# A change to a kernel

A Trainium2 kernel in Tile for eight cores. Each change is traced through the code before it is run; then its result is given, and at the end why.

## The inputs

From the reference program:

~~~python
D_MODEL = 1024
BATCH = 1
SEQ = 256
DEPTH = 2
A_WIDTH = D_MODEL // 2
A_GROUPS = 4
A_GROUP_CH = A_WIDTH // A_GROUPS
A_CHUNK = 128
B_HEAD_DIM = 64
B_HEADS = (D_MODEL // 2) // B_HEAD_DIM
B_WIDTH = B_HEADS * B_HEAD_DIM
MOBA_BLOCK = 256
MOBA_TOPK = 3
MOBA_Q_CHUNK = 8
C_HEAD_DIM = 64
C_HEADS = D_MODEL // C_HEAD_DIM
C_WIDTH = C_HEADS * C_HEAD_DIM
DILATED_CONFIGS = ((128, 1), (512, 4), (2048, 16))
DIL_BLOCK = 128
EVEN_IN = 3 * A_WIDTH + 4 * B_WIDTH
EVEN_MIX = A_WIDTH + B_WIDTH
ODD_IN = 4 * C_WIDTH
N_EVEN = (DEPTH + 1) // 2
N_ODD = DEPTH // 2
NORM_EPS = 1e-6
kernel_name = "hybrid_gmlp_moba_dilated_trunk"
_drawn_inputs = setup_float32
def setup_float32(seed: int = 0) -> dict:
    key = jax.random.key(0)
    ks = jax.random.split(key, 11)
    f32 = jnp.float32
    nrm = jax.random.normal
    return {
        "x": nrm(ks[0], (BATCH, SEQ, D_MODEL), f32),
        "norm_g": 1.0 + 0.05 * nrm(ks[1], (DEPTH, D_MODEL), f32),
        "final_norm_g": 1.0 + 0.05 * nrm(ks[2], (D_MODEL,), f32),
        "ab_w_in": nrm(ks[3], (N_EVEN, D_MODEL, EVEN_IN), f32) * D_MODEL ** -0.5,
        "ab_w_out": nrm(ks[4], (N_EVEN, EVEN_MIX, D_MODEL), f32) * EVEN_MIX ** -0.5,
        "gmlp_ln_g": 1.0 + 0.05 * nrm(ks[5], (N_EVEN, A_WIDTH), f32),
        "gmlp_ln_b": 0.02 * nrm(ks[6], (N_EVEN, A_WIDTH), f32),
        "gmlp_w_s": nrm(ks[7], (N_EVEN, A_GROUPS, A_CHUNK, A_CHUNK), f32) * A_CHUNK ** -0.5,
        "gmlp_b_s": 1.0 + 0.1 * nrm(ks[8], (N_EVEN, A_GROUPS, A_CHUNK), f32),
        "c_w_in": nrm(ks[9], (N_ODD, D_MODEL, ODD_IN), f32) * D_MODEL ** -0.5,
        "c_w_out": nrm(ks[10], (N_ODD, C_WIDTH, D_MODEL), f32) * C_WIDTH ** -0.5,
    }
def setup_float32(seed=0):
    import zlib
    import numpy as np
    out = dict(_drawn_inputs(seed))
    spreads = {}
    factors = {'gmlp_ln_g': 6.24, 'gmlp_ln_b': 23.588, 'gmlp_b_s': 3.219}
    for name, (base, spread) in spreads.items():
        noise = np.random.default_rng([zlib.crc32(name.encode()), seed]).standard_normal(out[name].shape)
        drawn = base * np.exp(spread * noise) if base else spread * noise
        out[name] = __import__('jax').numpy.asarray(drawn.astype(out[name].dtype))
    for name, factor in factors.items():
        out[name] = (out[name] * factor).astype(out[name].dtype)
    return out
def setup_inputs():
    return {k: jnp.asarray(v).astype(jnp.bfloat16) for k, v in setup_float32(0).items()}
~~~

## The kernel

This version passes the check below.

~~~python
import math
import numpy as np
from concourse import mybir, bass
from concourse.masks import make_identity
BF = mybir.dt.bfloat16
F32 = mybir.dt.float32
I32 = mybir.dt.int32
Act = mybir.ActivationFunctionType
Alu = mybir.AluOpType
AX = mybir.AxisListType
ET = mybir.EngineType
NEG = -1e30
EPS = 1e-6
def input_shard_spec():
    a8 = ("core_a", "core_b", "hbm")
    return {
        "ab_w_out": (None, None, a8),
        "c_w_out": (None, None, a8),
        "gmlp_ln_g": (None, a8),
        "gmlp_ln_b": (None, a8),
        "gmlp_w_s": (None, ("core_a", "core_b"), None, None),
        "gmlp_b_s": (None, ("core_a", "core_b"), None),
        "final_norm_g": (a8,),
    }
def to_bf(v):
    u = np.array([v], np.float32).view(np.uint32)
    u = (u + 0x8000) & 0xFFFF0000
    return float(u.astype(np.uint32).view(np.float32)[0])
def kernel(tc, ins, outs):
    nc = tc.nc
    V, S, G, T = nc.vector, nc.scalar, nc.gpsimd, nc.tensor
    x = ins["x"][0]
    w0 = ins["ab_w_in"][0].rearrange("(k p) n -> p k n", p=128)
    w1 = ins["c_w_in"][0].rearrange("(k p) n -> p k n", p=128)
    wo0_d, wo1_d = ins["ab_w_out"][0], ins["c_w_out"][0]
    out = outs[0][0]
    with tc.sbuf_pool(name="sbuf", bufs=1) as pool, tc.psum_pool(name="psum", bufs=4) as pp:
        def sb(shape, dt, name):
            return pool.tile(shape, dt, name=name)
        def pair(shape, dt, name):
            return [sb(shape, dt, f"{name}{t}") for t in range(2)]
        def ps(shape, dt=F32, tag="z"):
            return pp.tile(shape, dt, name="ps_" + tag, tag=tag, bufs={"z": 4, "at": 2, "rb": 1, "w": 1}[tag])
        xs = pair([128, 1024], BF, "xs")
        gin = sb([16, 128], BF, "gin")
        w0s = {n: sb([128, 8, w], BF, "w0" + n) for n, w in (("va", 64), ("uk", 128), ("q", 64), ("vb", 64), ("gg", 128))}
        src = dict(va=("va", 0, 512), u=("uk", 0, 0), k=("uk", 64, 2048), q=("q", 0, 1536), vb=("vb", 0, 2560),
                   ga=("gg", 0, 1024), gb=("gg", 64, 3072))
        ws = sb([128, 128], BF, "ws")
        bs = sb([1, 128], BF, "bs")
        lng = sb([128, 64], BF, "lng")
        lnb = sb([128, 64], BF, "lnb")
        g1 = sb([128, 1], BF, "g1")
        xown = sb([128, 2, 128], BF, "xown")
        wo0 = sb([128, 8, 128], BF, "wo0")
        w1s = [sb([128, 8, 128], BF, f"w1s{j}") for j in range(4)]
        wo1 = sb([128, 8, 128], BF, "wo1")
        fg = sb([128, 128], BF, "fg")
        st_s, st_r = sb([128, 4], F32, "st_s"), sb([128, 8, 4], F32, "st_r")
        y0, y0r = pair([128, 128], BF, "y0_"), pair([128, 8, 128], BF, "y0r")
        p1, p1r = pair([128, 128], BF, "p1_"), pair([128, 8, 128], BF, "p1r")
        s1, s1r = pair([128, 1], F32, "s1_"), pair([128, 8, 1], F32, "s1r")
        y1, y1r = pair([128, 128], BF, "y1_"), pair([128, 8, 128], BF, "y1r")
        p3, p3r = pair([128, 128], BF, "p3_"), pair([128, 8, 128], BF, "p3r")
        s3, s3r = pair([128, 1], F32, "s3_"), pair([128, 8, 1], F32, "s3r")
        recvs = [st_r] + y0r + p1r + s1r + y1r + p3r + s3r
        with tc.collective(replica_groups=[list(range(8))], shared_outs=[d[:] for d in recvs], sems=len(recvs)) as cc, \
                tc.manual_schedule(engines={ET.PE, ET.DVE, ET.Activation, ET.Pool, ET.SP}):
            nsem = [0]
            def gather(dst, s):
                sem = cc.sems[nsem[0]]
                nsem[0] += 1
                inc = cc.remote_dma_broadcast_einops(dst[:], s[:], remote_sem=sem, repeat="R p f -> S p R f")
                cc.wait_inc(sem, inc, acquire=[dst[:]])
            def after(d, op):
                tc.add_manual_dep(d.ins, op.ins.name, mybir.DependencyInfo(mybir.DependencyClass.Sync, mybir.DependencyReason.DATA), reason="prefetch order")
            nc.scalar.dma_start(out=gin[:], in_=ins["norm_g"].rearrange("l (k p) -> (l k) p", p=128))
            for t in range(2):
                for hf in range(2):
                    nc.sync.dma_start(out=xs[t][:, hf * 512:hf * 512 + 512], in_=x[t * 128:(t + 1) * 128, hf * 512:hf * 512 + 512])
            S.preload_act_table(Act.Gelu_apprx_tanh)
            pa = nc.scalar.partition_id()
            psy = nc.sync.partition_id()
            def ldw0(e, pid, i):
                n, o, c = src[i]
                e.dma_start(out=w0s[n][:, :, o:o + 64], in_=w0[:, :, bass.ds(pid * 64 + c, 64)])
            ldw0(nc.scalar, pa, "va")
            ldw0(nc.scalar, pa, "u")
            ldw0(nc.sync, psy, "k")
            ldw0(nc.sync, psy, "q")
            nc.sync.dma_start(out=ws[:], in_=ins["gmlp_w_s"][0, 0])
            nc.sync.dma_start(out=lng[:], in_=ins["gmlp_ln_g"][0].partition_broadcast(128))
            nc.sync.dma_start(out=lnb[:], in_=ins["gmlp_ln_b"][0].partition_broadcast(128))
            nc.sync.dma_start(out=bs[:], in_=ins["gmlp_b_s"][0, 0:1, :])
            ldw0(nc.sync, psy, "ga")
            ldw0(nc.sync, psy, "gb")
            ldw0(nc.sync, psy, "vb")
            nc.sync.dma_start(out=g1[:], in_=ins["norm_g"][1, bass.ds(psy * 128, 128)].rearrange("(p o) -> p o", o=1))
            wsrc = sb([128, 512], BF, "wsrc")
            V.memset(wsrc[:], 0.0)
            di = sb([128, 128], I32, "di")
            idb = sb([128, 128], BF, "idb")
            G.iota(di[:], pattern=[[-1, 128]], base=256, channel_multiplier=1)
            make_identity(nc, idb[:])
            mb0 = sb([128, 128], BF, "mb0")
            G.memset(mb0[:], 0.0)
            G.affine_select(out=mb0[:], in_=mb0[:], pattern=[[-1, 128]], compare_op=Alu.is_ge, fill=NEG, base=0, channel_multiplier=1)
            ones = sb([128, 64], BF, "ones")
            V.memset(ones[:], 1.0)
            mhalf = sb([128, 2], F32, "mhalf")
            V.memset(mhalf[:], -0.5)
            idf = sb([128, 128], F32, "idf")
            V.tensor_copy(idf[:], idb[:])
            idk = sb([128, 128], F32, "idk")
            KS = 0.125 ** 0.5
            V.tensor_scalar(idk[:], idb[:], KS, None, Alu.mult)
            wps = ps([128, 512], tag="w")
            def warm(n, w=512):
                for _ in range(n):
                    T.matmul(wps[:, 0:w], wsrc[:, 0:128], wsrc[:, 0:w], start=True, stop=True, skip_group_check=True)
            m4i, m16i = sb([128, 128], I32, "m4i"), sb([128, 128], I32, "m16i")
            m4, m16, df = sb([128, 128], F32, "m4"), sb([128, 128], F32, "m16"), sb([128, 128], F32, "df")
            cnt = sb([128, 2, 128], F32, "cnt")
            cv = cnt[:].rearrange("p a b -> p (a b)")
            bhi, blo = sb([128, 256], BF, "bhi"), sb([128, 256], BF, "blo")
            e0, e2, e3 = (sb([128, 256], F32, f"e{i}") for i in (0, 2, 3))
            l2, l3 = math.log(2.0), math.log(3.0)
            h2, h3 = to_bf(l2), to_bf(l3)
            def consts1():
                V.tensor_single_scalar(m4i[:], di[:], 3, Alu.bitwise_and)
                V.tensor_single_scalar(m16i[:], di[:], 15, Alu.bitwise_and)
            def consts2():
                G.tensor_single_scalar(m4[:], m4i[:], 0, Alu.is_equal)
                G.tensor_single_scalar(m16[:], m16i[:], 0, Alu.is_equal)
                G.tensor_tensor(m4[:], m4[:], m16[:], Alu.add)
                G.tensor_copy(df[:], di[:])
            def consts3():
                G.tensor_scalar(e0[:, 0:128], df[:], 256.0, None, Alu.is_le)
                G.tensor_scalar(e0[:, 128:256], df[:], 256.0, None, Alu.is_ge)
                G.tensor_tensor(cnt[:, 0, :], e0[:, 0:128], m4[:], Alu.add)
                G.tensor_scalar(m4[:], m4[:], 1.0, None, Alu.add)
                G.tensor_tensor(cnt[:, 1, :], e0[:, 128:256], m4[:], Alu.mult)
            def consts4():
                V.tensor_scalar(e0[:], cv, 0.0, NEG, Alu.is_equal, Alu.mult)
                V.tensor_scalar(e2[:], cv, 2.0, None, Alu.is_equal)
                V.tensor_scalar(e3[:], cv, 3.0, None, Alu.is_equal)
                V.scalar_tensor_tensor(e0[:], e2[:], h2, e0[:], Alu.mult, Alu.add)
                V.scalar_tensor_tensor(bhi[:], e3[:], h3, e0[:], Alu.mult, Alu.add)
                V.tensor_scalar(e2[:], e2[:], l2 - h2, None, Alu.mult)
                V.scalar_tensor_tensor(blo[:], e3[:], l3 - h3, e2[:], Alu.mult, Alu.add)
            def rpow(src_, n, name):
                r = sb([128, n], F32, name)
                G.tensor_tensor(r[:], src_, mhalf[:, 0:n], Alu.pow)
                return r
            consts1()
            hgT = sb([128, 8, 256], BF, "hgT")
            gT = sb([128, 16], F32, "gT")
            ssq = pair([128, 1], F32, "ssq0")
            junk = sb([128, 1024], BF, "junk")
            r0 = pair([128, 1], F32, "r0")
            warm(5)
            gp = ps([128, 16], BF, tag="at")
            T.transpose(gp[:], gin[:], idb[0:16, 0:16])
            V.tensor_copy(gT[:], gp[:])
            consts2()
            tps = []
            for t in range(2):
                for hf in range(2):
                    tp = ps([128, 4, 128], BF)
                    tps.append(tp)
                    for k in range(4):
                        T.transpose(tp[:, k, :], xs[t][:, (hf * 4 + k) * 128:(hf * 4 + k + 1) * 128], idb[:])
                    warm(3, 128)
                S.activation(junk[:], xs[t][:], Act.Square, scale=1.0 / 32.0, accum_out=ssq[t][:])
            def hg(i, a, b):
                t, k0 = i // 2, (i % 2) * 4
                V.tensor_tensor(hgT[:, k0 + a:k0 + b, t * 128:(t + 1) * 128], tps[i][:, a:b, :],
                                gT[:, k0 + a:k0 + b].unsqueeze(2).to_broadcast([128, b - a, 128]), Alu.mult)
            hg(0, 0, 4)
            hg(1, 0, 4)
            V.tensor_scalar(ssq[0][:], ssq[0][:], EPS, None, Alu.add)
            G.tensor_tensor(r0[0][:], ssq[0][:], mhalf[:, 0:1], Alu.pow)
            hg(2, 0, 4)
            for k in range(2, 4):
                S.activation(hgT[:, 4 + k, 128:256], tps[3][:, k, :], Act.Copy, scale=gT[:, 4 + k:5 + k])
            hg(3, 0, 2)
            V.tensor_scalar(ssq[1][:], ssq[1][:], EPS, None, Alu.add)
            G.tensor_tensor(r0[1][:], ssq[1][:], mhalf[:, 0:1], Alu.pow)
            vap = ps([128, 2, 64])
            gv = sb([128, 2, 64], F32, "gv")
            gsq = sb([128, 2, 64], F32, "gsq")
            for t in range(2):
                for k in range(8):
                    T.matmul(vap[:, t, :], hgT[:, k, t * 128:(t + 1) * 128], w0s["va"][:, k, :], start=(k == 0), stop=(k == 7))
            for t in range(2):
                S.activation(gv[:, t, :], vap[:, t, :], Act.Gelu_apprx_tanh, scale=r0[t][:], accum_out=st_s[:, t:t + 1])
                sti = V.scalar_tensor_tensor(gsq[:, t, :], gv[:, t, :], 1.0, gv[:, t, :], Alu.mult, Alu.mult, accum_out=st_s[:, 2 + t:3 + t])
            gather(st_r, st_s)
            rbp = ps([128, 256], tag="rb")
            for t in range(2):
                T.matmul(rbp[:, t * 128:(t + 1) * 128], r0[t][:].to_broadcast([128, 128]), idf[:], start=True, stop=True)
            ukp = ps([128, 256])
            for k in range(8):
                T.matmul(ukp[:], w0s["uk"][:, k, :], hgT[:, k, :], start=(k == 0), stop=(k == 7))
            uk = sb([128, 256], BF, "uk")
            rb0 = sb([128, 256], F32, "rb0")
            S.copy(rb0[:], rbp[:])
            V.tensor_tensor(uk[:], ukp[:], rb0[:], Alu.mult)
            gu = sb([128, 256], BF, "gu")
            S.activation(gu[0:64, :], uk[0:64, :], Act.Gelu_apprx_tanh)
            S.preload_act_table(Act.Exp)
            qp = ps([128, 256])
            for k in range(8):
                T.matmul(qp[64:128, :], w0s["q"][:, k, :], hgT[:, k, :], start=(k == 0), stop=(k == 7))
            q0 = sb([128, 256], BF, "q0")
            V.scalar_tensor_tensor(q0[64:128, :], qp[64:128, :], 0.125, rb0[64:128, :], Alu.mult, Alu.mult)
            wsm = sb([128, 128], BF, "wsm")
            G.affine_select(out=wsm[:], in_=ws[:], pattern=[[-1, 128]], compare_op=Alu.is_ge, fill=0.0, base=0, channel_multiplier=1)
            def scores(qT, ks, heads, t, bias):
                nk = (t + 1) * 128
                scs = []
                for h in heads:
                    sc = ps([128, nk])
                    scs.append(sc)
                    sl = slice(h, h + 64)
                    for b in range(t + 1):
                        T.matmul(sc[:, b * 128:(b + 1) * 128], qT[sl, :], ks[b][sl, :], start=(b == 0), stop=False, skip_group_check=True)
                    for bi, (a, e, rhs) in enumerate(bias):
                        T.matmul(sc[:, a:e], idb[:], rhs, start=False, stop=(bi == len(bias) - 1), skip_group_check=True)
                return scs
            def rowmax(scs, name):
                nmx = sb([128, len(scs)], F32, name)
                for i, sc in enumerate(scs):
                    V.tensor_reduce(nmx[:, i:i + 1], sc[:], AX.X, Alu.max, negate=True)
                return nmx
            def expo(sc, nmx, i, t, P, den):
                S.activation(P[:], sc[i][:], Act.Exp, bias=nmx[:, i:i + 1], scale=1.0, accum_out=den[:, i:i + 1])
            def ptrans(Ps, t):
                pt = ps([128, len(Ps), t + 1, 128], BF, tag="at")
                for i, P in enumerate(Ps):
                    for b in range(t + 1):
                        T.transpose(pt[:, i, b, :], P[:, b * 128:(b + 1) * 128], idb[:])
                return pt
            q0t = [q0[:, t * 128:(t + 1) * 128] for t in range(2)]
            k0t = [uk[:, t * 128:(t + 1) * 128] for t in range(2)]
            sc0, mx0, P0, den0, rd0, pt0, PT0, ovrp0 = [], [], [], [], [], [], [], []
            for t in range(2):
                sc0.append(scores(q0t[t], k0t, [64], t, [(t * 128, (t + 1) * 128, mb0[:])]))
            for t in range(2):
                mx0.append(rowmax(sc0[t], f"mx0{t}"))
                P0.append(sb([128, (t + 1) * 128], BF, f"P0{t}"))
                den0.append(sb([128, 1], F32, f"den0{t}"))
                expo(sc0[t], mx0[t], 0, t, P0[t], den0[t])
            wp = ps([128, 128], BF)
            T.transpose(wp[:], wsm[:], idb[:])
            wT = sb([128, 128], BF, "wT")
            V.tensor_copy(wT[:], wp[:])
            ggp = ps([128, 256])
            for k in range(8):
                T.matmul(ggp[:], w0s["gg"][:, k, :], hgT[:, k, :], start=(k == 0), stop=(k == 7))
            for t in range(2):
                pt0.append(ptrans([P0[t]], t))
                PT = sb([128, t + 1, 128], BF, f"PT0{t}")
                PT0.append(PT)
                rd = sb([128, 1], F32, f"rd0{t}")
                rd0.append(rd)
                S.copy(PT[:], pt0[t][:, 0])
            zg0, th0, gate0 = (sb([128, 256], BF, n) for n in ("zg0", "th0", "gate0"))
            ug = sb([128, 256], BF, "ug")
            V.tensor_tensor(zg0[:], ggp[:], rb0[:], Alu.mult)
            S.activation(th0[:], zg0[:], Act.Tanh, scale=0.5)
            V.reciprocal(rd0[0][:], den0[0][:])
            V.reciprocal(rd0[1][:], den0[1][:])
            vbp = ps([128, 2, 64])
            vb = pair([128, 64], BF, "vb")
            for t in range(2):
                for k in range(8):
                    T.matmul(vbp[:, t, :], hgT[:, k, t * 128:(t + 1) * 128], w0s["vb"][:, k, :], start=(k == 0), stop=(k == 7))
                if t == 0:
                    mxps = []
                    for tt in range(2):
                        mxp = ps([128, 128])
                        T.matmul(mxp[0:64, :], lnb[:], wT[:], start=True, stop=False)
                        T.matmul(mxp[0:64, :], ones[0:1, 0:64], bs[:], start=False, stop=False)
                        mxps.append(mxp)
            for t in range(2):
                S.activation(vb[t][:], vbp[:, t, :], Act.Copy, scale=r0[t][:])
            sm = sb([128, 4], F32, "sm")
            V.tensor_reduce(sm[:], st_r[:].rearrange("p r c -> p c r"), AX.X, Alu.add)
            s2 = sb([128, 2], F32, "s2")
            V.tensor_tensor(s2[:], sm[:, 0:2], sm[:, 0:2], Alu.mult)
            V.scalar_tensor_tensor(s2[:], sm[:, 2:4], 512.0, s2[:], Alu.mult, Alu.subtract)
            V.tensor_scalar(s2[:], s2[:], 0.0, 512.0 * 512.0 * EPS, Alu.max, Alu.add)
            rl = rpow(s2[:], 2, "rl")
            mu = sb([128, 2], F32, "mu")
            V.tensor_scalar(mu[:], sm[:, 0:2], 1.0 / 512.0, None, Alu.mult)
            vc = sb([128, 2, 64], BF, "vc")
            V.scalar_tensor_tensor(gate0[:], th0[:], 1.0, zg0[:], Alu.add, Alu.mult)
            for t in range(2):
                V.scalar_tensor_tensor(vc[:, t, :], gv[:, t, :], mu[:, t:t + 1], lng[:], Alu.subtract, Alu.mult)
            V.scalar_tensor_tensor(ug[0:64, :], gu[0:64, :], 0.5, gate0[0:64, :], Alu.mult, Alu.mult)
            wr = pair([128, 128], BF, "wr")
            gr0 = pair([128, 128], F32, "gr0")
            y0i, ovs = [], []
            for t in range(2):
                ovrp = ps([128, 2, 128], tag="at")
                ovs.append(ovrp)
                T.matmul(ovrp[64:128, 0, :], rd0[t][:].to_broadcast([128, 64]), idf[:], start=True, stop=True)
            for t in range(2):
                V.tensor_scalar(wr[t][:], wT[:], rl[:, t:t + 1], 512.0, Alu.mult, Alu.mult)
                V.scalar_tensor_tensor(gr0[t][64:128, :], ovs[t][64:128, 0, :], 0.5, gate0[64:128, t * 128:(t + 1) * 128], Alu.mult, Alu.mult)
            for t in range(2):
                sl = slice(t * 128, (t + 1) * 128)
                T.matmul(mxps[t][0:64, :], vc[:, t, :], wr[t][:], start=False, stop=True)
                for b in range(t + 1):
                    T.matmul(ovs[t][64:128, 1, :], vb[b][:], PT0[t][:, b, :], start=(b == 0), stop=(b == t))
                y0i.append(V.tensor_tensor(y0[t][0:64, :], mxps[t][0:64, :], ug[0:64, sl], Alu.mult))
                V.tensor_tensor(y0[t][64:128, :], ovs[t][64:128, 1, :], gr0[t][64:128, :], Alu.mult)
                gather(y0r[t], y0[t])
            consts3()
            def ldw1(j, hf, dep):
                after(nc.sync.dma_start(out=w1s[j][:, hf * 4:hf * 4 + 4, :],
                                        in_=w1[:, hf * 4:hf * 4 + 4, bass.ds(psy * 128 + j * 1024, 128)]), dep)
            for o in (0, 64):
                after(nc.sync.dma_start(out=wo0[o:o + 64], in_=wo0_d[o * 8:o * 8 + 512, :].rearrange("(r p) n -> p r n", p=64)), sti)
            after(nc.sync.dma_start(out=xown[:], in_=x.rearrange("(t p) d -> p t d", p=128)[:, :, bass.ds(psy * 128, 128)]), sti)
            for j in (1, 0):
                for hf in range(2):
                    ldw1(j, hf, sti)
            for hf in range(2):
                ldw1(2, hf, y0i[1])
            consts4()
            h1T = pair([128, 128], BF, "h1T")
            p1i = []
            for t in range(2):
                hp = ps([128, 128])
                T.matmul(hp[:], xown[:, t, :], idb[:], start=True, stop=False)
                if t == 0:
                    warm(7, 128)
                for r in range(8):
                    T.matmul(hp[:], wo0[:, r, :], y0r[t][:, r, :], start=False, stop=(r == 7))
                p1i.append(V.tensor_scalar(p1[t][:], hp[:], g1[:], None, Alu.mult))
                gather(p1r[t], p1[t])
                sq = sb([128, 128], BF, f"sq{t}")
                S.activation(sq[:], hp[:], Act.Square, scale=1.0 / 32.0)
                sp = ps([128, 1], tag="at")
                T.matmul(sp[:], sq[:], ones[:, 0:1], start=True, stop=True)
                V.tensor_scalar(s1[t][:], sp[:], EPS / 8, None, Alu.add)
                gather(s1r[t], s1[t])
                S.copy(h1T[t][:], hp[:])
            for hf in range(2):
                ldw1(3, hf, p1i[1])
            warm(6, 128)
            qk1, v1, gate1 = pair([128, 2, 128], BF, "qk1"), pair([128, 128], BF, "v1"), pair([128, 128], BF, "gate1")
            zg1, th1, r1 = pair([128, 128], BF, "zg1"), pair([128, 128], BF, "th1"), [None, None]
            rb1, gp1, gr1 = [None, None], [None, None], pair([128, 128], F32, "gr1")
            def rstat(src_, name):
                ss = sb([128, 1], F32, "ss" + name)
                V.tensor_reduce(ss[:], src_[:].rearrange("p r c -> p c r"), AX.X, Alu.add)
                return rpow(ss[:], 1, "r" + name)
            def projqk(t):
                kq = ps([128, 2, 128])
                for j in (1, 0):
                    for r in range(8):
                        T.matmul(kq[:, j, :], w1s[j][:, r, :], p1r[t][:, r, :], start=(r == 0), stop=(r == 7))
                return kq
            def projv(t):
                vp = ps([128, 128])
                for r in range(8):
                    T.matmul(vp[:], p1r[t][:, r, :], w1s[2][:, r, :], start=(r == 0), stop=(r == 7))
                return vp
            def projg(t):
                gpt = ps([128, 128])
                for r in range(8):
                    T.matmul(gpt[:], w1s[3][:, r, :], p1r[t][:, r, :], start=(r == 0), stop=(r == 7))
                return gpt
            rb1p = ps([128, 2, 128], tag="rb")
            def rbc(t):
                T.matmul(rb1p[:, t, :], r1[t][:].to_broadcast([128, 128]), idk[:], start=True, stop=True)
                rbs = sb([128, 128], F32, f"rbs{t}")
                S.copy(rbs[:], rb1p[:, t, :])
                return rbs
            def evqk(t, kq, rb):
                V.tensor_tensor(qk1[t][:], kq[:], rb[:].unsqueeze(1).to_broadcast([128, 2, 128]), Alu.mult)
            def evv(t, vp):
                S.activation(v1[t][:], vp[:], Act.Copy, scale=r1[t][:])
            def gatez(t, gpt, rb):
                V.scalar_tensor_tensor(zg1[t][:], gpt[:], 1.0 / KS, rb[:], Alu.mult, Alu.mult)
                S.activation(th1[t][:], zg1[t][:], Act.Tanh, scale=0.5)
                V.scalar_tensor_tensor(gate1[t][:], th1[t][:], 1.0, zg1[t][:], Alu.add, Alu.mult)
            def sc1f(t):
                nk, o = (t + 1) * 128, (0 if t == 1 else 128)
                return scores(qk1[t][:, 0, :], [qk1[b][:, 1, :] for b in range(t + 1)], [0, 64], t,
                              [(0, nk, bhi[:, o:256]), (0, nk, blo[:, o:256])])
            def soft(t, sc):
                nmx = rowmax(sc, f"mx1{t}")
                den = sb([128, 2], F32, f"den1{t}")
                Ps = []
                for i in range(2):
                    P = sb([128, (t + 1) * 128], BF, f"P1{t}{i}")
                    expo(sc, nmx, i, t, P, den)
                    Ps.append(P)
                rd = sb([128, 2], F32, f"rd1{t}")
                V.reciprocal(rd[:], den[:])
                return Ps, rd
            def trans(t, Ps):
                pt = [ps([128, t + 1, 128], BF, tag="at") for _ in range(2)]
                PT = [sb([128, t + 1, 128], BF, f"PT1{t}{i}") for i in range(2)]
                for i in range(2):
                    for b in range(t + 1):
                        T.transpose(pt[i][:, b, :], Ps[i][:, b * 128:(b + 1) * 128], idb[:])
                S.copy(PT[0][:], pt[0][:])
                V.tensor_copy(PT[1][:], pt[1][:])
                return PT
            def grf(t, rd):
                ovrp = ps([128, 2, 128], tag="at")
                for i, h in enumerate((0, 64)):
                    T.matmul(ovrp[h:h + 64, 0, :], rd[:, i:i + 1].to_broadcast([128, 64]), idf[:], start=True, stop=True)
                V.scalar_tensor_tensor(gr1[t][:], ovrp[:, 0, :], 0.5, gate1[t][:], Alu.mult, Alu.mult)
                return ovrp
            def outv(t, PT, ovrp):
                for i, h in enumerate((0, 64)):
                    for b in range(t + 1):
                        T.matmul(ovrp[h:h + 64, 1, :], v1[b][:, i * 64:i * 64 + 64], PT[i][:, b, :], start=(b == 0), stop=(b == t))
                y = V.tensor_tensor(y1[t][:], ovrp[:, 1, :], gr1[t][:], Alu.mult)
                gather(y1r[t], y1[t])
                return y
            r1[0] = rstat(s1r[0], "10")
            r1[1] = rstat(s1r[1], "11")
            kq0 = projqk(0)
            rb_0 = rbc(0)
            evqk(0, kq0, rb_0)
            vp0 = projv(0)
            evv(0, vp0)
            s0 = sc1f(0)
            rb_1 = rbc(1)
            Ps0, rd10 = soft(0, s0)
            kq1 = projqk(1)
            evqk(1, kq1, rb_1)
            gp0 = projg(0)
            PTa = trans(0, Ps0)
            gatez(0, gp0, rb_0)
            s1_ = sc1f(1)
            ov0 = grf(0, rd10)
            Ps1, rd11 = soft(1, s1_)
            y1a = outv(0, PTa, ov0)
            vp1 = projv(1)
            evv(1, vp1)
            gp1_ = projg(1)
            gatez(1, gp1_, rb_1)
            PTb = trans(1, Ps1)
            ov1 = grf(1, rd11)
            y1b = outv(1, PTb, ov1)
            for hf in range(2):
                after(nc.sync.dma_start(out=wo1[:, hf * 4:hf * 4 + 4, :], in_=wo1_d[hf * 512:hf * 512 + 512, :].rearrange("(r p) n -> p r n", p=128)), p1i[1])
            after(nc.sync.dma_start(out=fg[:], in_=ins["final_norm_g"][:].partition_broadcast(128)), p1i[1])
            ob, r3 = pair([128, 1024], BF, "ob"), [None, None]
            for t in range(2):
                op = ps([128, 128])
                T.matmul(op[:], h1T[t][:], idb[:], start=True, stop=False)
                if t == 1:
                    r3[0] = rstat(s3r[0], "30")
                for r in range(8):
                    T.matmul(op[:], y1r[t][:, r, :], wo1[:, r, :], start=False, stop=(r == 7))
                S.activation(junk[:, t * 128:(t + 1) * 128], op[:], Act.Square, scale=1.0 / 32.0, accum_out=s3[t][:])
                V.tensor_tensor(p3[t][:], op[:], fg[:], Alu.mult)
                V.tensor_scalar(s3[t][:], s3[t][:], EPS / 8, None, Alu.add)
                gather(s3r[t], s3[t])
                gather(p3r[t], p3[t])
            r3[1] = rstat(s3r[1], "31")
            for t in range(2):
                c = 768
                pv = p3r[t][:].rearrange("p r c -> p (r c)")
                V.tensor_scalar(ob[t][:, 0:c], pv[:, 0:c], r3[t][:], None, Alu.mult)
                S.activation(ob[t][:, c:1024], pv[:, c:1024], Act.Copy, scale=r3[t][:])
                nc.sync.dma_start(out=out[t * 128:(t + 1) * 128, 0:c], in_=ob[t][:, 0:c])
                nc.scalar.dma_start(out=out[t * 128:(t + 1) * 128, c:1024], in_=ob[t][:, c:1024])
~~~

## The check

Each version is built for the chip and then run in the instruction-level simulator with its race detector on. The run must end, and the outputs must be finite and agree with the reference within bounds. A version can fail by a data race, a semaphore race, a deadlock, NaN or inf, wrong values, a read of memory that it has not written, or a refusal by the build. The simulator fills memory that was never written with NaN and refuses most reads of bytes that still belong to an earlier tile. Tile gives a tile its slot at its first write; tiles of one tag take their slots in the order in which the code first writes them, while other ready work may be reordered; a deadlock over slots is found when the kernel is built.

## Change 1, to the kernel above

~~~diff
--- before.py
+++ after.py
@@ -22,6 +22,7 @@
         "gmlp_b_s": (None, ("core_a", "core_b"), None),
         "final_norm_g": (a8,),
     }
+ENG = {ET.PE, ET.DVE, ET.Activation, ET.Pool, ET.SP}
 def to_bf(v):
     u = np.array([v], np.float32).view(np.uint32)
     u = (u + 0x8000) & 0xFFFF0000
@@ -64,8 +65,52 @@
         p3, p3r = pair([128, 128], BF, "p3_"), pair([128, 8, 128], BF, "p3r")
         s3, s3r = pair([128, 1], F32, "s3_"), pair([128, 8, 1], F32, "s3r")
         recvs = [st_r] + y0r + p1r + s1r + y1r + p3r + s3r
+        wsrc, ones, mhalf = sb([128, 512], BF, "wsrc"), sb([128, 64], BF, "ones"), sb([128, 2], F32, "mhalf")
+        idb, mb0, di = sb([128, 128], BF, "idb"), sb([128, 128], BF, "mb0"), sb([128, 128], I32, "di")
+        idf, idk = sb([128, 128], F32, "idf"), sb([128, 128], F32, "idk")
+        KS = 0.125 ** 0.5
+        m4i, m16i = sb([128, 128], I32, "m4i"), sb([128, 128], I32, "m16i")
+        m4, m16 = sb([128, 128], F32, "m4"), sb([128, 128], F32, "m16")
+        cnt = sb([128, 2, 128], F32, "cnt")
+        cv = cnt[:].rearrange("p a b -> p (a b)")
+        bhi, blo = sb([128, 256], BF, "bhi"), sb([128, 256], BF, "blo")
+        e0, e2, e3 = (sb([128, 256], F32, f"e{i}") for i in (0, 2, 3))
+        l2, l3 = math.log(2.0), math.log(3.0)
+        h2, h3 = to_bf(l2), to_bf(l3)
+        with tc.manual_schedule(engines=ENG):
+            nc.scalar.dma_start(out=gin[:], in_=ins["norm_g"].rearrange("l (k p) -> (l k) p", p=128))
+            for t in range(2):
+                for hf in range(2):
+                    nc.sync.dma_start(out=xs[t][:, hf * 512:hf * 512 + 512], in_=x[t * 128:(t + 1) * 128, hf * 512:hf * 512 + 512])
+            V.memset(wsrc[:], 0.0)
+            make_identity(nc, idb[:])
+            G.iota(di[:], pattern=[[-1, 128]], base=256, channel_multiplier=1)
+            G.memset(mb0[:], 0.0)
+            G.affine_select(out=mb0[:], in_=mb0[:], pattern=[[-1, 128]], compare_op=Alu.is_ge, fill=NEG, base=0, channel_multiplier=1)
+            V.memset(ones[:], 1.0)
+            V.memset(mhalf[:], -0.5)
+            V.tensor_single_scalar(m4i[:], di[:], 3, Alu.bitwise_and)
+            V.tensor_single_scalar(m16i[:], di[:], 15, Alu.bitwise_and)
+            V.tensor_copy(idf[:], idb[:])
+            V.tensor_scalar(idk[:], idb[:], KS, None, Alu.mult)
+            V.tensor_single_scalar(m4[:], m4i[:], 0, Alu.is_equal)
+            V.tensor_single_scalar(m16[:], m16i[:], 0, Alu.is_equal)
+            V.tensor_tensor(m4[:], m4[:], m16[:], Alu.add)
+            V.scalar_tensor_tensor(cnt[:, 0, :], di[:], 256, m4[:], Alu.is_le, Alu.add)
+            V.tensor_scalar(m4[:], m4[:], 1.0, None, Alu.add)
+            V.scalar_tensor_tensor(cnt[:, 1, :], di[:], 256, m4[:], Alu.is_ge, Alu.mult)
+            V.tensor_scalar(e0[:], cv, 0.0, NEG, Alu.is_equal, Alu.mult)
+        def consts_hi():
+            V.tensor_scalar(e2[:], cv, 2.0, None, Alu.is_equal)
+            V.tensor_scalar(e3[:], cv, 3.0, None, Alu.is_equal)
+        def consts_mid():
+            V.scalar_tensor_tensor(e0[:], e2[:], h2, e0[:], Alu.mult, Alu.add)
+            V.scalar_tensor_tensor(bhi[:], e3[:], h3, e0[:], Alu.mult, Alu.add)
+        def consts_lo():
+            V.tensor_scalar(e2[:], e2[:], l2 - h2, None, Alu.mult)
+            V.scalar_tensor_tensor(blo[:], e3[:], l3 - h3, e2[:], Alu.mult, Alu.add)
         with tc.collective(replica_groups=[list(range(8))], shared_outs=[d[:] for d in recvs], sems=len(recvs)) as cc, \
-                tc.manual_schedule(engines={ET.PE, ET.DVE, ET.Activation, ET.Pool, ET.SP}):
+                tc.manual_schedule(engines=ENG):
             nsem = [0]
             def gather(dst, s):
                 sem = cc.sems[nsem[0]]
@@ -74,10 +119,6 @@
                 cc.wait_inc(sem, inc, acquire=[dst[:]])
             def after(d, op):
                 tc.add_manual_dep(d.ins, op.ins.name, mybir.DependencyInfo(mybir.DependencyClass.Sync, mybir.DependencyReason.DATA), reason="prefetch order")
-            nc.scalar.dma_start(out=gin[:], in_=ins["norm_g"].rearrange("l (k p) -> (l k) p", p=128))
-            for t in range(2):
-                for hf in range(2):
-                    nc.sync.dma_start(out=xs[t][:, hf * 512:hf * 512 + 512], in_=x[t * 128:(t + 1) * 128, hf * 512:hf * 512 + 512])
             S.preload_act_table(Act.Gelu_apprx_tanh)
             pa = nc.scalar.partition_id()
             psy = nc.sync.partition_id()
@@ -96,63 +137,14 @@
             ldw0(nc.sync, psy, "gb")
             ldw0(nc.sync, psy, "vb")
             nc.sync.dma_start(out=g1[:], in_=ins["norm_g"][1, bass.ds(psy * 128, 128)].rearrange("(p o) -> p o", o=1))
-            wsrc = sb([128, 512], BF, "wsrc")
-            V.memset(wsrc[:], 0.0)
-            di = sb([128, 128], I32, "di")
-            idb = sb([128, 128], BF, "idb")
-            G.iota(di[:], pattern=[[-1, 128]], base=256, channel_multiplier=1)
-            make_identity(nc, idb[:])
-            mb0 = sb([128, 128], BF, "mb0")
-            G.memset(mb0[:], 0.0)
-            G.affine_select(out=mb0[:], in_=mb0[:], pattern=[[-1, 128]], compare_op=Alu.is_ge, fill=NEG, base=0, channel_multiplier=1)
-            ones = sb([128, 64], BF, "ones")
-            V.memset(ones[:], 1.0)
-            mhalf = sb([128, 2], F32, "mhalf")
-            V.memset(mhalf[:], -0.5)
-            idf = sb([128, 128], F32, "idf")
-            V.tensor_copy(idf[:], idb[:])
-            idk = sb([128, 128], F32, "idk")
-            KS = 0.125 ** 0.5
-            V.tensor_scalar(idk[:], idb[:], KS, None, Alu.mult)
             wps = ps([128, 512], tag="w")
             def warm(n, w=512):
                 for _ in range(n):
                     T.matmul(wps[:, 0:w], wsrc[:, 0:128], wsrc[:, 0:w], start=True, stop=True, skip_group_check=True)
-            m4i, m16i = sb([128, 128], I32, "m4i"), sb([128, 128], I32, "m16i")
-            m4, m16, df = sb([128, 128], F32, "m4"), sb([128, 128], F32, "m16"), sb([128, 128], F32, "df")
-            cnt = sb([128, 2, 128], F32, "cnt")
-            cv = cnt[:].rearrange("p a b -> p (a b)")
-            bhi, blo = sb([128, 256], BF, "bhi"), sb([128, 256], BF, "blo")
-            e0, e2, e3 = (sb([128, 256], F32, f"e{i}") for i in (0, 2, 3))
-            l2, l3 = math.log(2.0), math.log(3.0)
-            h2, h3 = to_bf(l2), to_bf(l3)
-            def consts1():
-                V.tensor_single_scalar(m4i[:], di[:], 3, Alu.bitwise_and)
-                V.tensor_single_scalar(m16i[:], di[:], 15, Alu.bitwise_and)
-            def consts2():
-                G.tensor_single_scalar(m4[:], m4i[:], 0, Alu.is_equal)
-                G.tensor_single_scalar(m16[:], m16i[:], 0, Alu.is_equal)
-                G.tensor_tensor(m4[:], m4[:], m16[:], Alu.add)
-                G.tensor_copy(df[:], di[:])
-            def consts3():
-                G.tensor_scalar(e0[:, 0:128], df[:], 256.0, None, Alu.is_le)
-                G.tensor_scalar(e0[:, 128:256], df[:], 256.0, None, Alu.is_ge)
-                G.tensor_tensor(cnt[:, 0, :], e0[:, 0:128], m4[:], Alu.add)
-                G.tensor_scalar(m4[:], m4[:], 1.0, None, Alu.add)
-                G.tensor_tensor(cnt[:, 1, :], e0[:, 128:256], m4[:], Alu.mult)
-            def consts4():
-                V.tensor_scalar(e0[:], cv, 0.0, NEG, Alu.is_equal, Alu.mult)
-                V.tensor_scalar(e2[:], cv, 2.0, None, Alu.is_equal)
-                V.tensor_scalar(e3[:], cv, 3.0, None, Alu.is_equal)
-                V.scalar_tensor_tensor(e0[:], e2[:], h2, e0[:], Alu.mult, Alu.add)
-                V.scalar_tensor_tensor(bhi[:], e3[:], h3, e0[:], Alu.mult, Alu.add)
-                V.tensor_scalar(e2[:], e2[:], l2 - h2, None, Alu.mult)
-                V.scalar_tensor_tensor(blo[:], e3[:], l3 - h3, e2[:], Alu.mult, Alu.add)
             def rpow(src_, n, name):
                 r = sb([128, n], F32, name)
                 G.tensor_tensor(r[:], src_, mhalf[:, 0:n], Alu.pow)
                 return r
-            consts1()
             hgT = sb([128, 8, 256], BF, "hgT")
             gT = sb([128, 16], F32, "gT")
             ssq = pair([128, 1], F32, "ssq0")
@@ -162,53 +154,52 @@
             gp = ps([128, 16], BF, tag="at")
             T.transpose(gp[:], gin[:], idb[0:16, 0:16])
             V.tensor_copy(gT[:], gp[:])
-            consts2()
             tps = []
-            for t in range(2):
-                for hf in range(2):
-                    tp = ps([128, 4, 128], BF)
-                    tps.append(tp)
-                    for k in range(4):
-                        T.transpose(tp[:, k, :], xs[t][:, (hf * 4 + k) * 128:(hf * 4 + k + 1) * 128], idb[:])
+            for i in range(4):
+                t, hf = i // 2, i % 2
+                tp = [ps([128, 4, 128], BF)] if i < 3 else [ps([128, 2, 128], BF), ps([128, 2, 128], BF, tag="rb")]
+                n = 4 // len(tp)
+                for k in range(4):
+                    T.transpose(tp[k // n][:, k % n, :], xs[t][:, (hf * 4 + k) * 128:(hf * 4 + k + 1) * 128], idb[:])
+                tps += tp
+                if i in (1, 2):
                     warm(3, 128)
-                S.activation(junk[:], xs[t][:], Act.Square, scale=1.0 / 32.0, accum_out=ssq[t][:])
-            def hg(i, a, b):
-                t, k0 = i // 2, (i % 2) * 4
-                V.tensor_tensor(hgT[:, k0 + a:k0 + b, t * 128:(t + 1) * 128], tps[i][:, a:b, :],
-                                gT[:, k0 + a:k0 + b].unsqueeze(2).to_broadcast([128, b - a, 128]), Alu.mult)
-            hg(0, 0, 4)
-            hg(1, 0, 4)
+                if hf == 1:
+                    S.activation(junk[:], xs[t][:], Act.Square, scale=1.0 / 32.0, accum_out=ssq[t][:])
+            def hg(tp, t, k0, n):
+                V.tensor_tensor(hgT[:, k0:k0 + n, t * 128:(t + 1) * 128], tp[:],
+                                gT[:, k0:k0 + n].unsqueeze(2).to_broadcast([128, n, 128]), Alu.mult)
+            hg(tps[0], 0, 0, 4)
             V.tensor_scalar(ssq[0][:], ssq[0][:], EPS, None, Alu.add)
             G.tensor_tensor(r0[0][:], ssq[0][:], mhalf[:, 0:1], Alu.pow)
-            hg(2, 0, 4)
-            for k in range(2, 4):
-                S.activation(hgT[:, 4 + k, 128:256], tps[3][:, k, :], Act.Copy, scale=gT[:, 4 + k:5 + k])
-            hg(3, 0, 2)
+            hg(tps[1], 0, 4, 4)
+            hg(tps[2], 1, 0, 4)
             V.tensor_scalar(ssq[1][:], ssq[1][:], EPS, None, Alu.add)
             G.tensor_tensor(r0[1][:], ssq[1][:], mhalf[:, 0:1], Alu.pow)
-            vap = ps([128, 2, 64])
+            for k in range(6, 8):
+                S.activation(hgT[:, k, 128:256], tps[4][:, k - 6, :], Act.Copy, scale=gT[:, k:k + 1])
+            hg(tps[3], 1, 4, 2)
             gv = sb([128, 2, 64], F32, "gv")
             gsq = sb([128, 2, 64], F32, "gsq")
             for t in range(2):
+                vap = ps([128, 64])
                 for k in range(8):
-                    T.matmul(vap[:, t, :], hgT[:, k, t * 128:(t + 1) * 128], w0s["va"][:, k, :], start=(k == 0), stop=(k == 7))
-            for t in range(2):
-                S.activation(gv[:, t, :], vap[:, t, :], Act.Gelu_apprx_tanh, scale=r0[t][:], accum_out=st_s[:, t:t + 1])
+                    T.matmul(vap[:], hgT[:, k, t * 128:(t + 1) * 128], w0s["va"][:, k, :], start=(k == 0), stop=(k == 7))
+                S.activation(gv[:, t, :], vap[:], Act.Gelu_apprx_tanh, scale=r0[t][:], accum_out=st_s[:, t:t + 1])
                 sti = V.scalar_tensor_tensor(gsq[:, t, :], gv[:, t, :], 1.0, gv[:, t, :], Alu.mult, Alu.mult, accum_out=st_s[:, 2 + t:3 + t])
             gather(st_r, st_s)
-            rbp = ps([128, 256], tag="rb")
-            for t in range(2):
-                T.matmul(rbp[:, t * 128:(t + 1) * 128], r0[t][:].to_broadcast([128, 128]), idf[:], start=True, stop=True)
             ukp = ps([128, 256])
             for k in range(8):
                 T.matmul(ukp[:], w0s["uk"][:, k, :], hgT[:, k, :], start=(k == 0), stop=(k == 7))
-            uk = sb([128, 256], BF, "uk")
+            rbp = ps([128, 256], tag="rb")
+            for t in range(2):
+                T.matmul(rbp[:, t * 128:(t + 1) * 128], r0[t][:].to_broadcast([128, 128]), idf[:], start=True, stop=True)
             rb0 = sb([128, 256], F32, "rb0")
             S.copy(rb0[:], rbp[:])
+            S.preload_act_table(Act.Exp)
+            consts_hi()
+            uk = sb([128, 256], BF, "uk")
             V.tensor_tensor(uk[:], ukp[:], rb0[:], Alu.mult)
-            gu = sb([128, 256], BF, "gu")
-            S.activation(gu[0:64, :], uk[0:64, :], Act.Gelu_apprx_tanh)
-            S.preload_act_table(Act.Exp)
             qp = ps([128, 256])
             for k in range(8):
                 T.matmul(qp[64:128, :], w0s["q"][:, k, :], hgT[:, k, :], start=(k == 0), stop=(k == 7))
@@ -216,6 +207,14 @@
             V.scalar_tensor_tensor(q0[64:128, :], qp[64:128, :], 0.125, rb0[64:128, :], Alu.mult, Alu.mult)
             wsm = sb([128, 128], BF, "wsm")
             G.affine_select(out=wsm[:], in_=ws[:], pattern=[[-1, 128]], compare_op=Alu.is_ge, fill=0.0, base=0, channel_multiplier=1)
+            wp = ps([128, 128], BF)
+            T.transpose(wp[:], wsm[:], idb[:])
+            wT = sb([128, 128], BF, "wT")
+            V.tensor_copy(wT[:], wp[:])
+            u2, ui, tu, gu = (sb([128, 256], dt, n) for n, dt in (("u2", F32), ("ui", F32), ("tu", F32), ("gu", F32)))
+            G.tensor_tensor(u2[0:64], uk[0:64], uk[0:64], Alu.mult)
+            G.tensor_scalar(u2[0:64], u2[0:64], 0.044715, 1.0, Alu.mult, Alu.add)
+            G.tensor_tensor(ui[0:64], u2[0:64], uk[0:64], Alu.mult)
             def scores(qT, ks, heads, t, bias):
                 nk = (t + 1) * 128
                 scs = []
@@ -246,15 +245,25 @@
             sc0, mx0, P0, den0, rd0, pt0, PT0, ovrp0 = [], [], [], [], [], [], [], []
             for t in range(2):
                 sc0.append(scores(q0t[t], k0t, [64], t, [(t * 128, (t + 1) * 128, mb0[:])]))
+            sm, s2, mu = sb([128, 4], F32, "sm"), sb([128, 2], F32, "s2"), sb([128, 2], F32, "mu")
+            V.tensor_reduce(sm[:], st_r[:].rearrange("p r c -> p c r"), AX.X, Alu.add)
+            V.tensor_tensor(s2[:], sm[:, 0:2], sm[:, 0:2], Alu.mult)
             for t in range(2):
                 mx0.append(rowmax(sc0[t], f"mx0{t}"))
+                if t == 0:
+                    V.scalar_tensor_tensor(s2[:], sm[:, 2:4], 512.0, s2[:], Alu.mult, Alu.subtract)
                 P0.append(sb([128, (t + 1) * 128], BF, f"P0{t}"))
                 den0.append(sb([128, 1], F32, f"den0{t}"))
                 expo(sc0[t], mx0[t], 0, t, P0[t], den0[t])
-            wp = ps([128, 128], BF)
-            T.transpose(wp[:], wsm[:], idb[:])
-            wT = sb([128, 128], BF, "wT")
-            V.tensor_copy(wT[:], wp[:])
+                if t == 0:
+                    S.activation(tu[0:64], ui[0:64], Act.Tanh, scale=0.7978845608028654)
+            V.tensor_scalar(s2[:], s2[:], 0.0, 512.0 * 512.0 * EPS, Alu.max, Alu.add)
+            rl = rpow(s2[:], 2, "rl")
+            G.scalar_tensor_tensor(gu[0:64], tu[0:64], 1.0, uk[0:64], Alu.add, Alu.mult)
+            V.tensor_scalar(mu[:], sm[:, 0:2], 1.0 / 512.0, None, Alu.mult)
+            vc = sb([128, 2, 64], BF, "vc")
+            for t in range(2):
+                V.scalar_tensor_tensor(vc[:, t, :], gv[:, t, :], mu[:, t:t + 1], lng[:], Alu.subtract, Alu.mult)
             ggp = ps([128, 256])
             for k in range(8):
                 T.matmul(ggp[:], w0s["gg"][:, k, :], hgT[:, k, :], start=(k == 0), stop=(k == 7))
@@ -285,20 +294,8 @@
                         mxps.append(mxp)
             for t in range(2):
                 S.activation(vb[t][:], vbp[:, t, :], Act.Copy, scale=r0[t][:])
-            sm = sb([128, 4], F32, "sm")
-            V.tensor_reduce(sm[:], st_r[:].rearrange("p r c -> p c r"), AX.X, Alu.add)
-            s2 = sb([128, 2], F32, "s2")
-            V.tensor_tensor(s2[:], sm[:, 0:2], sm[:, 0:2], Alu.mult)
-            V.scalar_tensor_tensor(s2[:], sm[:, 2:4], 512.0, s2[:], Alu.mult, Alu.subtract)
-            V.tensor_scalar(s2[:], s2[:], 0.0, 512.0 * 512.0 * EPS, Alu.max, Alu.add)
-            rl = rpow(s2[:], 2, "rl")
-            mu = sb([128, 2], F32, "mu")
-            V.tensor_scalar(mu[:], sm[:, 0:2], 1.0 / 512.0, None, Alu.mult)
-            vc = sb([128, 2, 64], BF, "vc")
             V.scalar_tensor_tensor(gate0[:], th0[:], 1.0, zg0[:], Alu.add, Alu.mult)
-            for t in range(2):
-                V.scalar_tensor_tensor(vc[:, t, :], gv[:, t, :], mu[:, t:t + 1], lng[:], Alu.subtract, Alu.mult)
-            V.scalar_tensor_tensor(ug[0:64, :], gu[0:64, :], 0.5, gate0[0:64, :], Alu.mult, Alu.mult)
+            V.scalar_tensor_tensor(ug[0:64, :], gu[0:64, :], 0.25, gate0[0:64, :], Alu.mult, Alu.mult)
             wr = pair([128, 128], BF, "wr")
             gr0 = pair([128, 128], F32, "gr0")
             y0i, ovs = [], []
@@ -317,7 +314,8 @@
                 y0i.append(V.tensor_tensor(y0[t][0:64, :], mxps[t][0:64, :], ug[0:64, sl], Alu.mult))
                 V.tensor_tensor(y0[t][64:128, :], ovs[t][64:128, 1, :], gr0[t][64:128, :], Alu.mult)
                 gather(y0r[t], y0[t])
-            consts3()
+            consts_mid()
+            consts_lo()
             def ldw1(j, hf, dep):
                 after(nc.sync.dma_start(out=w1s[j][:, hf * 4:hf * 4 + 4, :],
                                         in_=w1[:, hf * 4:hf * 4 + 4, bass.ds(psy * 128 + j * 1024, 128)]), dep)
@@ -329,28 +327,31 @@
                     ldw1(j, hf, sti)
             for hf in range(2):
                 ldw1(2, hf, y0i[1])
-            consts4()
             h1T = pair([128, 128], BF, "h1T")
-            p1i = []
+            p1i, hps = [], []
             for t in range(2):
                 hp = ps([128, 128])
+                hps.append(hp)
                 T.matmul(hp[:], xown[:, t, :], idb[:], start=True, stop=False)
-                if t == 0:
-                    warm(7, 128)
+            warm(18, 128)
+            for t in range(2):
                 for r in range(8):
-                    T.matmul(hp[:], wo0[:, r, :], y0r[t][:, r, :], start=False, stop=(r == 7))
+                    T.matmul(hps[t][:], wo0[:, r, :], y0r[t][:, r, :], start=False, stop=(r == 7))
+            sqs = pair([128, 128], BF, "sq")
+            for t in range(2):
+                hp = hps[t]
                 p1i.append(V.tensor_scalar(p1[t][:], hp[:], g1[:], None, Alu.mult))
                 gather(p1r[t], p1[t])
-                sq = sb([128, 128], BF, f"sq{t}")
-                S.activation(sq[:], hp[:], Act.Square, scale=1.0 / 32.0)
+                S.activation(sqs[t][:], hp[:], Act.Square, scale=1.0 / 32.0)
+            for t in range(2):
                 sp = ps([128, 1], tag="at")
-                T.matmul(sp[:], sq[:], ones[:, 0:1], start=True, stop=True)
+                T.matmul(sp[:], sqs[t][:], ones[:, 0:1], start=True, stop=True)
                 V.tensor_scalar(s1[t][:], sp[:], EPS / 8, None, Alu.add)
                 gather(s1r[t], s1[t])
-                S.copy(h1T[t][:], hp[:])
+                S.copy(h1T[t][:], hps[t][:])
             for hf in range(2):
                 ldw1(3, hf, p1i[1])
-            warm(6, 128)
+            warm(14, 128)
             qk1, v1, gate1 = pair([128, 2, 128], BF, "qk1"), pair([128, 128], BF, "v1"), pair([128, 128], BF, "gate1")
             zg1, th1, r1 = pair([128, 128], BF, "zg1"), pair([128, 128], BF, "th1"), [None, None]
             rb1, gp1, gr1 = [None, None], [None, None], pair([128, 128], F32, "gr1")
@@ -358,9 +359,11 @@
                 ss = sb([128, 1], F32, "ss" + name)
                 V.tensor_reduce(ss[:], src_[:].rearrange("p r c -> p c r"), AX.X, Alu.add)
                 return rpow(ss[:], 1, "r" + name)
-            def projqk(t):
+            def projqk(t, mid=None):
                 kq = ps([128, 2, 128])
                 for j in (1, 0):
+                    if j == 0 and mid is not None:
+                        mid()
                     for r in range(8):
                         T.matmul(kq[:, j, :], w1s[j][:, r, :], p1r[t][:, r, :], start=(r == 0), stop=(r == 7))
                 return kq
@@ -427,8 +430,9 @@
                 return y
             r1[0] = rstat(s1r[0], "10")
             r1[1] = rstat(s1r[1], "11")
-            kq0 = projqk(0)
-            rb_0 = rbc(0)
+            rbl = []
+            kq0 = projqk(0, lambda: rbl.append(rbc(0)))
+            rb_0 = rbl[0]
             evqk(0, kq0, rb_0)
             vp0 = projv(0)
             evv(0, vp0)
@@ -459,6 +463,7 @@
                 op = ps([128, 128])
                 T.matmul(op[:], h1T[t][:], idb[:], start=True, stop=False)
                 if t == 1:
+                    warm(10, 128)
                     r3[0] = rstat(s3r[0], "30")
                 for r in range(8):
                     T.matmul(op[:], y1r[t][:, r, :], wo1[:, r, :], start=False, stop=(r == 7))
~~~

### Trace

**Step 1. Hunks in order.**
- `ENG` replaces the literal engine set.
- A new block before the collective holds the `gin` and `xs` loads and all constants up to `e0`. `df` is gone and the constants move from G to V. `consts_hi/mid/lo` replace `consts1..4`.
- The transposes: part 3 is split into a `z` tile and an `rb` tile, so `tps` has five entries. `hg` gets a new signature.
- `vap` becomes two `z` tiles, and `rbp` is written after `ukp`.
- The Exp preload is earlier. The gelu of u is built from `u2, ui, tu, gu`, and its factor goes from 0.5 to 0.25.
- `wp`/`wT`, the statistics `sm, s2, rl, mu` and `vc` move earlier.
- `hp` tiles are both opened first, then both are accumulated. Gathers reorder to p1, p1, s1, s1. Warm counts change.
- `rbc(0)` runs inside `projqk(0)`. A `warm(10, 128)` is added at the end.

**Step 2. Do the moved constants hold the same numbers?** `m4 = (di&3==0) + (di&15==0)`, as before. `cnt[:,0,:] = (di<=256) + m4` and, after `m4` gains 1.0, `cnt[:,1,:] = (di>=256) * m4`. The old code did the same through `df` and `e0`. `e0 = (cnt==0)*NEG` follows.

The integer `256` compared with an int32 input could be a question of immediate encoding. The Trainium skill's page on DVE scalar operands says an instruction immediate is fp32, and that integer inputs are converted exactly below 2^24; `di` spans 129 to 383. The comparison is exact.

**Step 3. Constant readers and writers.** `consts_hi` writes `e2, e3` from `cv`. `consts_mid` reads `e2, e3, e0` and writes `e0, bhi`. `consts_lo` rescales `e2` and then writes `blo`. `bhi` uses the unscaled `e2`, because it precedes the rescale on V. The first reader of `bhi` and `blo` is `sc1f(0)`, later in the code. `idb, idf, idk, mhalf, ones, wsrc, mb0` are all written in the first block, under the same names as their later readers use. `df` has no reader left.

**Step 4. Five transposed tiles.** i=0: one z tile, n=4, k//4=0. i=3: two tiles, n=2, so k=0,1 go to `tps[3]` and k=2,3 to `tps[4]`, columns 0 and 1. Source is `xs[1][:, (4+k)*128...]`. The evacuations are `hg(tps[0],0,0,4)`, `hg(tps[1],0,4,4)`, `hg(tps[2],1,0,4)`, `hg(tps[3],1,4,2)`, and the Copy for k=6,7 from `tps[4][:, k-6, :]`. All 16 blocks of `hgT` are written once, with the matching `gT` column. ACT and DVE now read different banks for part 3, so the split separates those two readers.

**Step 5. Can the four z slots lock?** Numbered by first write:
- z1–z4 are `tps[0..3]`. `vap` t=0 is z5, freed by `hg(tps[0])`; `vap` t=1 is z6, by `hg(tps[1])`; `ukp` z7, by `hg(tps[2])`; `qp` z8, by `hg(tps[3])`.
- `wp` z9 needs z5, read by the first `gv` activation. `sc0[0]` z10 needs z6; `sc0[1]` z11 needs z7, read by the `uk` multiply; `ggp` z12 needs z8, read by `q0`.
- `vbp` z13 needs z9, read by the `wT` copy. `mxps` z14 and z15 need z10 and z11, read by rowmax and expo.
- `hp` z16 needs z12 (`zg0`), and the second `hp` z17 needs z13 (the two `vb` copies).
- `kq0` z18 and `vp0` z19 need the `mxps`, read by the `y0` multiplies. `s0` z20, z21 need both `hp`, whose last reader is `S.copy(h1T[t][:], hps[t][:])`. `kq1` z22 needs `evqk(0)`, `gp0` z23 needs `evv(0)`, `s1_` z24, z25 need the softmax of `s0`; `vp1` z26 needs `evqk(1)`, `gp1_` z27 needs `gatez(0)`, and the two `op` need `s1_`'s readers.

Every release is written before the tile that needs it. The loop that opens both `hp` tiles holds two banks, and neither waits on the other.

**Step 6. The other tags.** `rb`: `tps[4]`, then `rbp` after the Copy activations for k=6,7, then `rb1p` after `S.copy(rb0[:], rbp[:])`. The `rbp` matmul follows `vap` t=1, which needs those same Copies already. `at`: `gp`, two `ptrans`, two `ovrp`, two `sp`, then the tiles of `trans` and `grf`, as in the old order; each `sp` needs the corresponding `y0` multiply. No cycle forms.

**Step 7. Could the reordered engine streams wait in a ring?** V: `uk`, `q0`, `wT`, `sm` (waits for the gathered `st_r`), `s2`, `rowmax` 0, `s2`, `rowmax` 1, `s2`, `mu`, `vc`. Of this core's data, the `st_r` gather needs only `st_s`, finished before `uk`. G: `wsm`, `u2`, `u2`, `ui`, then `rl` (from V), then `gu` (from `tu`). S: `rb0`, expo 0, `tu`, expo 1. `tu` needs `ui`, which needs `uk`; `rl` needs the last `s2` on V, behind `sm` and rowmax 1, whose scores come from PE. Nothing earlier needs anything later, and all cores run this same order.

**Step 8. Is the rebuilt gelu right?** `u2 = 0.044715u²+1`, `ui = u2*u`, `tu = tanh(0.79788*ui)`, `gu = (1+tu)*u`, twice the tanh-gelu. `ug` therefore takes 0.25 in place of 0.5. All accesses stay in partitions 0–63, where `uk` holds u. Tanh sits in the Exp set by the Trainium skill's ScalarE page, so the earlier preload serves it. Both `gv` gelus precede the preload. The G operands are all SBUF, which respects the ban on PSUM. Whether `G.scalar_tensor_tensor` is accepted by the builder is not shown; this leaves a small build risk.

**Step 9. Open accumulation groups.** The first `hp` starts with `start=True, stop=False`, the second likewise in another bank; `warm(18, 128)` writes the `w` bank only. The skill's PSUM page confines a `first_mm` clear to one bank and the written quadrants, so neither start clears the other's bits. `rbc(0)` between `kq[:,1]` and `kq[:,0]` writes the `rb` bank. The `kq` group for j=1 has already stopped when j=0 starts, so its values stay.

**Step 10. Gathers.** Calls: 1 + 2 + 2 + 2 + 2 + 2 + 2 = 13, equal to `len(recvs)`. Each takes its own semaphore by call order, so the new p1, p1, s1, s1 order changes which index goes with which buffer, consistently on all cores. Sources `p1[t]` and `s1[t]` are never rewritten. `p1i[1]` exists before `ldw1(3, ...)`, and the SP loads it depends on (`g1`, `wo0` and `xown` among them) precede it on the queue.

**Step 11. Moved statistics.** `rl`, `mu` and `vc` read `sm`, `gv`, `lng`, all written earlier. `s2` is squared, subtracted and clamped in the same V order. `wr` reads `wT` and `rl`, both ready. SBUF grows by under 4 KiB against roughly 80 KiB of printed tiles.

**Step 12. Forecast.** No fault followed from the traced lines. The riskiest new access is the fifth transpose tile in the `rb` slot, closed by the k=6,7 Copy activations that precede `rbp`'s first write. What remains open is the acceptance of `G.scalar_tensor_tensor` and of loads issued in a separate schedule block before the collective. A pass is expected.

Verdict before the run: it passes the check (chance of passing: 80 in 100).

### Result

The version was refused by the build.

~~~text
ValueError: I-369: Engine Pool is invalid for TensorScalarPtr instruction. Must be DVE. A scalar_tensor_tensor runs only on the Vector engine (DVE), and the compiler refuses the program. Use nc.vector.scalar_tensor_tensor
~~~

## Trying a fix

Step 8 left this open. The refused TensorScalarPtr on Engine Pool is `G.scalar_tensor_tensor(gu[0:64], ...)`, the only such call on `G`; change 1 added it. The repair forms (tu + 1) * uk on DVE, as the message advises. Every other printed `scalar_tensor_tensor` is already on `V`.

~~~diff
--- before.py
+++ after.py
@@ -260,5 +260,5 @@
             V.tensor_scalar(s2[:], s2[:], 0.0, 512.0 * 512.0 * EPS, Alu.max, Alu.add)
             rl = rpow(s2[:], 2, "rl")
-            G.scalar_tensor_tensor(gu[0:64], tu[0:64], 1.0, uk[0:64], Alu.add, Alu.mult)
+            V.scalar_tensor_tensor(gu[0:64], tu[0:64], 1.0, uk[0:64], Alu.add, Alu.mult)
             V.tensor_scalar(mu[:], sm[:, 0:2], 1.0 / 512.0, None, Alu.mult)
             vc = sb([128, 2, 64], BF, "vc")
~~~

The operands, operators and partitions stay the same, so `gu` keeps its values and the refusal goes. DVE now waits for `tu`, but `tu` needs only `ui` from Pool and ACT's earlier work, and both row maxima precede the new wait, so no ring forms. The refusal may have hidden a later fault, such as the mixed int32 and fp32 inputs that build `cnt`, or the separate schedule block before the collective. A pass is likely. Chance of passing: 80 in 100.

The patched version passed the check.

The run confirms that the refusal is gone and that nothing behind it fails the check; the patched version was not run on a chip. The patch cures the fault. It gives up Pool as the engine for this product: `mu` and both `vc` writes on `V` now stand behind a wait for `tu`. A `G.tensor_scalar` that adds 1.0 followed by a `G.tensor_tensor` multiply could keep it on Pool, but that was not tried.

## Why change 1 failed

The deciding rule comes from the message: a `scalar_tensor_tensor` runs only on the Vector engine. Operand values, partitions and order play no part in it. Before the change these lines were safe because the gelu of u was one `S.activation` with `Act.Gelu_apprx_tanh`, and each `scalar_tensor_tensor` in the kernel was issued on `V`.

On a chip. The build refuses this version, so no program exists and nothing reaches a chip.

The trace in hindsight. Step 8 reached the line and left it open: "Whether `G.scalar_tensor_tensor` is accepted by the builder is not shown; this leaves a small build risk." That the operands are in SBUF was checked; the legality of the operation on its engine was then treated as minor, and step 12 still forecast a pass.

The printed code gave strong hints. In the passing kernel each `scalar_tensor_tensor` is on `V`, while the calls printed on `G` are `tensor_tensor`, `tensor_scalar`, `tensor_single_scalar`, `tensor_copy`, `affine_select`, `iota` and `memset`. There `consts3` on `G` spent a `tensor_scalar` and a `tensor_tensor` on the compare and add; the change fuses them into one `V.scalar_tensor_tensor` only when moving them to `V`. That is not proof, but it made the lone `G` use the riskiest new instruction. Step 12 gave that rank to the fifth transpose tile, which the patched version keeps.

Step 1's "the constants move from G to V" is too broad: `iota` and `mb0` stay on `G`, the `make_identity` call itself is unchanged, and `consts1` and `consts4` were already on `V`. The separate schedule block named in step 12 stands in the patched version, which passed.

To carry over. When a change adds an operation on an engine where the passing kernel never issues it, check that this engine accepts that operation, not only that its operands lie in memory the engine can reach. A `scalar_tensor_tensor` belongs on the Vector engine; to stay on Pool, its work must be written with operations that Pool accepts.
